# A change to a kernel

A Trainium2 kernel in Tile. Each change is traced through the code before it is run; then its result is given, and at the end why.

## The inputs

From the reference program:

~~~python
D_MODEL = 1024
BATCH = 1
SEQ = 1024
DEPTH = 1
CHUNK = 128
GM_GROUPS = 8
GM_WIDTH = 512
GM_GROUP_DIM = GM_WIDTH // GM_GROUPS
N_HEADS = 8
N_KV_HEADS = 2
HEAD_DIM = 64
Q_PER_KV = N_HEADS // N_KV_HEADS
Q_WIDTH = N_HEADS * HEAD_DIM
KV_WIDTH = N_KV_HEADS * HEAD_DIM
WINDOW = 128
BLOCK = 128
N_BRANCH = 2
D_FF = ((-(-8 * D_MODEL // 3) + 255) // 256) * 256
IN_WIDTH = 2 * GM_WIDTH + Q_WIDTH + 2 * KV_WIDTH + N_BRANCH * D_MODEL
N_MOD = 6
EPS = 1e-6
NEG_INF = -1e30
kernel_name = "hybrid_gmlp_swa_alibi_adaln_encoder"
_drawn_inputs = setup_inputs
def setup_inputs(seed: int = 0) -> dict:
    key = jax.random.key(seed)
    ks = jax.random.split(key, 20)
    f32 = jnp.float32
    def nrm(k, shape, scale):
        return jax.random.normal(k, shape, f32) * scale
    def gain(k, shape):
        return 1.0 + 0.02 * jax.random.normal(k, shape, f32)
    L, D = DEPTH, D_MODEL
    return {
        "x": nrm(ks[0], (BATCH, SEQ, D), 1.0),
        "c": nrm(ks[1], (BATCH, D), 1.0),
        "w_ada": nrm(ks[2], (L, D, N_MOD * D), 0.5 * D ** -0.5),
        "b_ada": nrm(ks[3], (L, N_MOD * D), 0.02),
        "norm1_g": gain(ks[4], (L, D)),
        "w_in": nrm(ks[5], (L, D, IN_WIDTH), D ** -0.5),
        "gm_v_g": gain(ks[6], (L, GM_WIDTH)),
        "gm_w_s": nrm(ks[7], (L, GM_GROUPS, CHUNK, CHUNK), CHUNK ** -0.5),
        "gm_b_s": gain(ks[8], (L, GM_GROUPS, CHUNK)),
        "q_norm_g": gain(ks[9], (L, HEAD_DIM)),
        "k_norm_g": gain(ks[10], (L, HEAD_DIM)),
        "attn_sink": nrm(ks[11], (L, N_HEADS), 0.5),
        "w_a": nrm(ks[12], (L, GM_WIDTH, D), GM_WIDTH ** -0.5),
        "w_b": nrm(ks[13], (L, Q_WIDTH, D), Q_WIDTH ** -0.5),
        "w_o": nrm(ks[14], (L, D, D), D ** -0.5),
        "norm2_g": gain(ks[15], (L, D)),
        "w_ffn_in": nrm(ks[16], (L, D, 2 * D_FF), D ** -0.5),
        "w_ffn_out": nrm(ks[17], (L, D_FF, D), D_FF ** -0.5),
    }
def setup_inputs(seed=0):
    import zlib
    import numpy as np
    out = dict(_drawn_inputs(seed))
    spreads = {}
    factors = {'b_ada': 2.792,
     'norm1_g': 8.0,
     'gm_v_g': 8.0,
     'gm_b_s': 8.0,
     'q_norm_g': 8.0,
     'k_norm_g': 8.0,
     'attn_sink': 8.0,
     'norm2_g': 8.0}
    for name, (base, spread) in spreads.items():
        noise = np.random.default_rng([zlib.crc32(name.encode()), seed]).standard_normal(out[name].shape)
        drawn = base * np.exp(spread * noise) if base else spread * noise
        out[name] = __import__('jax').numpy.asarray(drawn.astype(out[name].dtype))
    for name, factor in factors.items():
        out[name] = (out[name] * factor).astype(out[name].dtype)
    return out
~~~

## The kernel

This version passes the check below. Parts that the changes do not touch are left out, as marked.

~~~python
from contextlib import ExitStack
import concourse.bass as bass
import concourse.tile as tile
from concourse import mybir
from concourse.masks import make_identity
from concourse._compat import with_exitstack
F32 = mybir.dt.float32
F32R = mybir.dt.float32r
BF16 = mybir.dt.bfloat16
AF = mybir.ActivationFunctionType
ALU = mybir.AluOpType
AX = mybir.AxisListType
PSUM = bass.MemoryType.PSUM
P = 128
D = 1024
S = 1024
KT = D // P
HALF = 512
NT = HALF // P
NB = S // P
GW = 512
GROUPS = 8
HD = 64
NH = 8
NKV = 2
QPK = NH // NKV
DFF = 2816
NF = DFF // P
EPS = 1e-6
NEG = -1e30
UNIT = 1024
FA, FB, FC = 2, 1, 4
PLAIN_GATES = 2
ZEROS = (9, 1)
BIAS = 4
# ... lines 36 to 59 left out
):
# ... lines 61 to 63 left out
        def __init__(self, eng):
            self.eng = eng
        def __getattr__(self, name):
            f = getattr(self.eng, name)
            def call(*args, **kw):
                ins = f(*args, **kw)
                if in_order[0]:
                    tc.keep_in_program_order(ins)
                return ins
            return call
    V, A, G, T = (Engine(e) for e in (nc.vector, nc.scalar, nc.gpsimd, nc.tensor))
    pool = lambda name, bufs=1, **kw: tc.tile_pool(name=name, bufs=bufs, **kw)
    const = ctx.enter_context(pool("const"))
    wpool = ctx.enter_context(pool("wpool", 3))
    hpool = ctx.enter_context(pool("hpool", 4))
    mid = ctx.enter_context(pool("mid", 8))
    t2 = ctx.enter_context(pool("t2", 4))
    small = ctx.enter_context(pool("small", 4))
    dram = ctx.enter_context(tc.tile_pool(name="dram", bufs=1, space=bass.MemoryType.DRAM))
    psum = ctx.enter_context(pool("psum", 4, space=PSUM))
    n_names = [0]
    def nm(s):
        n_names[0] += 1
        return f"{s}_{n_names[0]}"
    def mm_bank():
        return psum.tile([P, 512], F32, tag="mm", name=nm("mm"))
    def at_bank():
        return psum.tile([P, 512], F32, tag="at", name=nm("at"))
    def tmp(dt=F32):
        return t2.tile([P, 512], dt, tag="t2", name=nm("t2"))
    def stream(tag):
        return t2.tile([P, 512], F32, tag=tag, name=nm(tag), bufs=2)
    def midt(dt, shape):
        return mid.tile([P, 2048], dt, tag="mid", name=nm("mid")).rearrange(
            "p (a b) -> p a b", a=shape
        )
    def hid():
        return hpool.tile([P, 2048], F32R, tag="h", name=nm("h")).rearrange(
            "p (a b) -> p a b", a=4
        )
    def sm(n, name):
        return small.tile([P, n], F32, tag=name, name=nm(name))
    def load(dst, src):
        tc.keep_in_program_order(nc.sync.dma_start(dst, src))
    def store(dst, src):
        nc.gpsimd.dma_start(dst, src)
    def ordered_store(dst, src):
        tc.keep_in_program_order(nc.gpsimd.dma_start(dst, src))
    def after(ins, prev):
        if prev is not None:
            tc.add_manual_dep(
                ins.ins, prev.ins.name,
                mybir.DependencyInfo(mybir.DependencyClass.NoSync, mybir.DependencyReason.DATA),
                reason="issue order")
        return ins
    def raw_unit(src):
        r = wpool.tile([P, UNIT], F32, tag="raw", name=nm("raw"))
        load(r, src)
        return r
    def unit(src, eng=None, raw=None):
        r = raw if raw is not None else raw_unit(src)
        h = wpool.tile([P, UNIT], F32R, tag="wh", name=nm("wh"))
        l = wpool.tile([P, UNIT], F32R, tag="wl", name=nm("wl"))
        A.copy(h, r)
        (eng or V).tensor_tensor(l, r, h.bitcast(F32), op=ALU.subtract)
        return h, l
    def mm3(out, a, b, first, last):
        T.matmul(out, a[0], b[0], start=first, stop=False)
        T.matmul(out, a[0], b[1], start=False, stop=False)
        T.matmul(out, a[1], b[0], start=False, stop=last)
    ident = const.tile([P, P], F32, tag="ident", name="ident")
    make_identity(nc, ident)
    crow = wpool.tile([P, UNIT], F32, tag="raw", name="crow")[:, :512]
    ones = const.tile([P, P], F32, tag="ones", name="ones")
    V.memset(ones, 1.0)
    zeros = const.tile([P, P], F32R, tag="zeros", name="zeros")
    V.tensor_scalar(zeros, ones, 0.0, None, op0=ALU.mult)
    V.memset(crow, 0.0)
    identr = const.tile([P, P], F32R, tag="identr", name="identr")
    V.tensor_copy(identr, ident)
    nhalf = const.tile([P, 16], F32, tag="nhalf", name="nhalf")
    V.memset(nhalf, -0.5)
    epsc = const.tile([P, 1], F32, tag="epsc", name="epsc")
    V.memset(epsc, EPS)
    cc = const.tile([P, 104], F32, tag="cc", name="cc")
    bada, g1c, g2c, bsT = cc[:, :48], cc[:, 48:56], cc[:, 56:64], cc[:, 64:72]
    ccol, silu_col = cc[:, 72:80], cc[:, 80:88]
    base = const.tile([P, 48], F32, tag="base", name="base")
    def load_cond():
        load(crow[0:2, :], c.rearrange("(a b) -> a b", a=2))
    def silu_rows():
        pcs = [at_bank() for _ in range(2)]
        for i, pc in enumerate(pcs):
            T.matmul(pc, ident[:, i : i + 1].to_broadcast([P, P]), crow, start=True, stop=True)
        return pcs
    def silu_cond(pcs, i0=0):
        for i, pc in enumerate(pcs, i0):
            A.activation(silu_c[:, i * 512 : (i + 1) * 512], pc, AF.Silu)
    mod = const.tile([P, 48], F32, tag="mod", name="mod")
    acc_mod = const.tile([P, 48], F32, tag="acc_mod", name="acc_mod")
    SH1, SC1, GT1, SH2, SC2, GT2 = (8 * i for i in range(6))
    def ada_base():
        for sc, g in ((SC1, g1c), (SC2, g2c)):
            V.scalar_tensor_tensor(out=base[:, sc : sc + 8], in0=bada[:, sc : sc + 8], scalar=1.0,
                                   in1=g, op0=ALU.add, op1=ALU.mult)
        V.tensor_scalar(base[:, GT1:SH2], bada[:, GT1:SH2], 0.5, None, op0=ALU.mult)
# ... lines 170 to 186 left out
    def ada_pair(k):
        r = midt(F32, 2)
        if k > 3:
            load(r.rearrange("p a b -> p (a b)"), w_ada1[k])
        else:
            for i in range(2):
                load(r[:, i, :], w_ada1[k, :, i * D : (i + 1) * D])
        return r
    x1d = dram.tile([D, S], F32, tag="x1d", name="x1d")
    hd = dram.tile([2, D, HALF], F32, tag="hd", name="hd")
    cd = dram.tile([P, D], F32, tag="cd", name="cd")
    pd = dram.tile([2, KT, 2, P, HALF], F32, tag="pd", name="pd")
    md = dram.tile([2, PLAIN_GATES * P, HALF], F32, tag="md", name="md")
    NP = NF // 2
    wS = dram.tile([NP, P, 4 * HALF], F32, tag="wS", name="wS")
    tA = dram.tile([NP, P, 4 * HALF], F32, tag="tA", name="tA")
    tB = dram.tile([NP, P, 4 * HALF], F32, tag="tB", name="tB")
# ... lines 204 to 206 left out
    silu_c = apool.tile([P, D], F32, tag="silu_c", name="silu_c")
    rows = apool.tile([P, GW + 2 * HD + NH], F32, tag="rows", name="rows")
    vgain, gq, gk = rows[:, :GW], rows[:, GW : GW + HD], rows[:, GW + HD : GW + 2 * HD]
    sinkb = rows[:, GW + 2 * HD :]
    gqk = apool.tile([P, HD], F32, tag="gqk", name="gqk")
    nsink = apool.tile([P, NH], F32, tag="nsink", name="nsink")
    bias = apool.tile([P, NH, 384], BF16, tag="bias", name="bias")
    def attention_constants():
        load(rows, rowv.partition_broadcast(P))
        tc.keep_in_program_order(V.scalar_tensor_tensor(
            out=gqk, in0=gq, scalar=HD ** -0.5, in1=gk, op0=ALU.mult, op1=ALU.mult))
        V.tensor_scalar(nsink, sinkb, -1.0, None, op0=ALU.mult)
    def bias_base():
        d0, d1 = tmp()[:, :384], tmp()[:, :384]
        G.iota(d0, pattern=[[1, 384]], base=-P, channel_multiplier=-1,
               allow_small_or_imprecise_dtypes=True)
        V.tensor_scalar(d1, d0, -1.0, None, op0=ALU.mult)
        V.tensor_tensor(d0, d0, d1, op=ALU.max)
        V.tensor_scalar(d1, d0, float(P), NEG, op0=ALU.is_gt, op1=ALU.mult)
        return d0, d1
    def build_bias(d0, d1, heads):
        for h in heads:
            V.scalar_tensor_tensor(
                out=bias[:, h, :], in0=d0, scalar=-(2.0 ** -(h + 1)), in1=d1, op0=ALU.mult,
                op1=ALU.add,
            )
    kbuf = apool.tile([P, 2, NKV, 5 * P], F32R, tag="kbuf", name="kbuf")
    def open_bank(bank, one, zero):
        T.matmul(bank, zero, one.unsqueeze(1).to_broadcast([P, 4, P]), start=True, stop=False)
    def keep_going(bank, one, zero, n):
        for _ in range(n):
            T.matmul(bank, zero, one.unsqueeze(1).to_broadcast([P, 4, P]), start=False, stop=False)
    def rstd(sums, n, r):
        ms = sm(5, "ms")
        V.tensor_scalar(ms[:, :n], sums, 1.0 / D, EPS, op0=ALU.mult, op1=ALU.add)
        G.tensor_tensor(r[:, :n], ms[:, :n], nhalf[:, :n], op=ALU.pow)
    def col_rstd(ss, n, r):
        pt = at_bank()
        for i in range(n):
            T.matmul(pt[:, i : i + 1], ss[:, i * P : (i + 1) * P], ones[:, 0:1], start=True, stop=True)
        rstd(pt[:, :n], n, r)
    def spread(r, n):
        bc = at_bank()
        for i in range(n):
            T.matmul(bc[:, i * P : (i + 1) * P], r[:, i : i + 1].to_broadcast([P, P]), ident,
                     start=True, stop=True)
        return bc[:, : n * P]
    def ss_tile():
        return small.tile([P, 640], F32, tag="ss", name=nm("ss"), bufs=1)
    rcol = [const.tile([P, 5], F32, tag=f"rcol{i}", name=f"rcol{i}") for i in range(4)]
    def sumsq(src, first, ss):
        if first:
            A.activation(ss, src, AF.Square)
        else:
            q = tmp()
            A.activation(q, src, AF.Square)
            V.tensor_tensor(ss, ss, q, op=ALU.add)
    def modulate(src, rb, k, sc, sh, hH, hL, dst):
        shift = mod[:, sh + k : sh + k + 1]
        V.scalar_tensor_tensor(out=dst, in0=src, scalar=mod[:, sc + k : sc + k + 1], in1=rb,
                               op0=ALU.mult, op1=ALU.mult)
        A.activation(hH, dst, AF.Identity, bias=shift)
        V.scalar_tensor_tensor(out=hL, in0=dst, scalar=shift, in1=hH.bitcast(F32),
                               op0=ALU.add, op1=ALU.subtract)
    def split(src, dh, dl, eng=None):
        A.copy(dh, src)
        (eng or V).tensor_tensor(dl, src, dh.bitcast(F32), op=ALU.subtract)
# ... lines 274 to 289 left out
    def v_tile(ps):
        vt = attp.tile([P, 2, P], F32R, tag="vt", name=nm("vt"), bufs=5)
        for h in range(NKV):
            split(ps[:, h * HD : (h + 1) * HD], vt[:, h, h * HD : (h + 1) * HD],
                  vt[:, h, (1 - h) * HD : (2 - h) * HD])
        return vt
    def k_scale(ps, r, kd):
        for h in range(NKV):
            V.scalar_tensor_tensor(
                out=kd[:, h, 0, :], in0=ps[:, h * HD : (h + 1) * HD], scalar=r[:, h : h + 1],
                in1=gqk, op0=ALU.mult, op1=ALU.mult,
            )
        V.tensor_copy(kd[:, :, 1, :], kd[:, :, 0, :])
    def k_transpose(i, kds):
        n = len(kds)
        pt = at_bank()
        for h in range(NKV):
            for a, kd in enumerate(kds):
                o = (h * n + a) * P
                T.transpose(pt[:, o : o + P], kd[:, h].rearrange("p a b -> p (a b)"), ident)
        src = pt[:, : NKV * n * P].rearrange("p (h t) -> p h t", h=NKV)
        cols = slice(i * P, (i + n) * P)
        A.copy(kbuf[:, 0, :, cols], src)
        V.tensor_tensor(kbuf[:, 1, :, cols], src, kbuf[:, 0, :, cols].bitcast(F32), op=ALU.subtract)
    def q_norm(q):
        qq = tmp()
        A.activation(qq, q, AF.Square)
        ms = sm(NH, "qms")
        V.tensor_reduce(out=ms, in_=qq.rearrange("p (h d) -> p h d", d=HD), axis=AX.X, op=ALU.add)
        V.tensor_scalar(ms, ms, 1.0 / HD, EPS, op0=ALU.mult, op1=ALU.add)
        r = sm(NH, "qrs")
        G.tensor_tensor(r, ms, nhalf[:, :NH], op=ALU.pow)
        return r
    def q_mult(q, r):
        q3 = q.rearrange("p (h d) -> p h d", d=HD)
        V.tensor_tensor(q3, q3, r.unsqueeze(2).to_broadcast([P, NH, HD]), op=ALU.mult)
    def q_split(q):
        q3 = q.rearrange("p (h d) -> p h d", d=HD)
        out = []
        for g in range(2):
            qg = q3[:, g * 4 : g * 4 + 4, :]
            qhl = attp.tile([P, 512], F32R, tag="pt", name=nm("qhl"), bufs=6)
            q4 = qhl.rearrange("p (h a d) -> p h a d", a=2, d=HD)
            split(qg, q4[:, :, 0, :], q4[:, :, 1, :])
            out.append(qhl)
        return out
    def q_transpose(qhls, qdst):
        for g, qhl in enumerate(qhls):
            pt = at_bank()
            for j in range(4):
                T.transpose(pt[:, j * P : (j + 1) * P].bitcast(F32R),
                            qhl[:, j * P : (j + 1) * P], identr)
            A.copy(qdst[:, g * 4 : g * 4 + 4, :], pt.rearrange("p (h t) -> p h t", t=P))
    def window(b, koff):
        lo = max(b - 1, 0)
        hi = min(b + 1, NB - 1)
        return lo - koff, hi - lo + 1, (lo - b + 1) * P
    act = [None]
    def scores(b, koff, kv, qs):
# ... lines 349 to 353 left out
        for j in range(QPK):
# ... lines 355 to 358 left out
            lb = attp.tile([P, 384], F32, tag="lb", name=nm("lb"), bufs=8)[:, :n]
# ... lines 360 to 365 left out
    def exps(lbs, nmx, es, kv):
        V.tensor_tensor(es, sinkb[:, kv * QPK : (kv + 1) * QPK], nmx, op=ALU.add)
        den = sm(QPK, "den")
        for j in range(QPK):
            act[0] = after(A.activation(lbs[j], lbs[j], AF.Exp, bias=nmx[:, j : j + 1], scale=-1.0,
                                        accum_out=den[:, j : j + 1]), act[0])
        act[0] = after(A.activation(es, es, AF.Exp), act[0])
        return den
    def normalise(lbs, es, den):
        V.tensor_tensor(den, den, es, op=ALU.add)
        V.reciprocal(den, den)
        for j in range(QPK):
            V.tensor_scalar(lbs[j], lbs[j], den[:, j : j + 1], None, op0=ALU.mult)
    def transposed(lbs):
        pts = []
        for c in range(0, lbs[0].shape[-1], P):
            pt = at_bank()
            for j in range(QPK):
                T.transpose(pt[:, j * P : (j + 1) * P], lbs[j][:, c : c + P], ident)
            pH = attp.tile([P, 512], F32R, tag="pt", name=nm("pH"), bufs=6)
            pL = attp.tile([P, 512], F32R, tag="pt", name=nm("pL"), bufs=6)
            split(pt, pH, pL)
            pts.append((pH, pL))
        return pts
# ... lines 390 to 404 left out
    EARLY = 6
# ... lines 406 to 408 left out
    def open_ffn():
        apool_ctx.close()
        fp = ffn_ctx.enter_context(pool("ffn"))
        fps.append(fp)
        for part in range(2):
            t = fp.tile([P, 2048], F32R, tag=f"b22{'hl'[part]}", name=nm("first"))
            firsts[part] = t
    def first_unit(i):
        r = raw_unit(w_gate[EARLY - 2 + i])
        h, l = (firsts[p][:, i * UNIT : (i + 1) * UNIT] for p in range(2))
        A.copy(h, r)
        V.tensor_tensor(l, r, h.bitcast(F32), op=ALU.subtract)
        return h, l
# ... lines 422 to 443 left out
    def ada_next(n, row=None):
        for i in range(n):
            col = ada_queue.pop(0)
            if row is None or i:
                r = raw_unit(w_ada2[col - GT1])
            else:
                r = fps[0].tile([P, UNIT], F32, tag="ru", name=nm("ru"))
                load(r, w_ada2[col - GT1])
            ada_late(r, col, silu_c if row is None else row)
    def ada_load():
        r = midt(F32, 2)
        for i in range(2):
            col = ada_queue.pop(0)
            load(r[:, i, :], w_ada2[col - GT1])
            ada_loaded.append((r[:, i, :], col))
    def halo_mod(xh, k):
        A.activation(xh[:, k, :], xh[:, k, :], AF.Identity, scale=mod[:, SC1 + k : SC1 + k + 1],
                     bias=mod[:, SH1 + k : SH1 + k + 1])
    def x_rows(hf, k):
        return xB[k * P : (k + 1) * P, :] if hf else xA[:, k * HALF : (k + 1) * HALF]
    def half(hf):
        base = hf * NT
        koff = 0 if hf == 0 else NT - 1
        if hf == 0:
# ... lines 468 to 482 left out
            wq0, wk0 = (wpool.tile([P, UNIT], F32, tag="raw", name=nm("raw")) for _ in range(2))
# ... lines 484 to 500 left out
            def square_dve(k):
                V.tensor_tensor(sq[k], xt[k], xt[k], op=ALU.mult)
            def column_sums(q, last=False):
                for i in range(NT):
                    T.matmul(total[:, i * P : (i + 1) * P], q[:, i * P : (i + 1) * P], ones,
                             start=False, stop=last and i == NT - 1)
# ... lines 507 to 527 left out
            wq, wk = ([wpool.tile([P, UNIT], F32R, tag=x, name=nm(x)) for x in ("wh", "wl")]
# ... lines 529 to 557 left out
        for k in range(KT):
            if hf == 0:
# ... lines 560 to 567 left out
                def low_part(w, w0, cs):
                    V.tensor_tensor(w[1][:, cs], w0[:, cs], w[0][:, cs].bitcast(F32), op=ALU.subtract)
# ... lines 570 to 591 left out
                def halo_four(b):
                    V.tensor_tensor(xh[:, b, :], xh[:, b, :],
                                    tot4[:, P : 2 * P].unsqueeze(1).to_broadcast([P, 4, P]), op=ALU.mult)
                    for a in range(b.start, b.stop):
                        halo_mod(xh, a)
                    A.copy(hl4[:, b, :], xh[:, b, :])
                def halo_low(b):
                    V.tensor_tensor(hl4[:, b.start + KT : b.stop + KT, :], xh[:, b, :],
                                    hl4[:, b, :].bitcast(F32), op=ALU.subtract)
                def halo_products(b, wk):
                    for a in range(b.start, b.stop):
                        o = (a % 4) * 256
                        mm3(kps[NT], (hl4[:, a, :], hl4[:, KT + a, :]),
                            [w[:, o : o + 256] for w in wk], a == 0, a == KT - 1)
# ... lines 606 to 612 left out
                if src is not None:
                    raw = raw_unit(src)
                    w_next = [wpool.tile([P, UNIT], F32R, tag=x, name=nm(x)) for x in ("wh", "wl")]
# ... lines 616 to 713 left out
        for b in range(3):
            w = 512 if hf == 0 and b < 2 else 256
            r = attp.tile([P, 512], F32, tag="pt", name=nm("kraw"), bufs=6)
# ... lines 717 to 719 left out
        def v_product(k):
            wv = wvs[k // 2]
            o = (k % 2) * 512
            for t in range(NT):
                cols = slice(t * P, (t + 1) * P)
                mm3(vps[t], (hH[k // 4][:, k % 4, cols], hL[k // 4][:, k % 4, cols]),
                     (wv[0][:, o : o + 512], wv[1][:, o : o + 512]), k == 0, k == KT - 1)
# ... lines 727 to 732 left out
        def prepare(eng=G):
            if srcs:
                units.append(unit(srcs.pop(0), eng))
        def begin_unit():
            r = raw_unit(srcs.pop(0))
            h, l = (wpool.tile([P, UNIT], F32R, tag=x, name=nm(x)) for x in ("wh", "wl"))
            A.copy(h, r)
            units.append((h, l))
            return lambda: V.tensor_tensor(l, r, h.bitcast(F32), op=ALU.subtract)
        def prepare_due():
            for _ in range(due[0]):
                prepare()
            due[0] = 0
        def gate_part(wg, pg, ks):
            for k in ks:
                kc = slice(k * P, (k + 1) * P)
                mm3(pg, (wg[0][:, kc], wg[1][:, kc]),
                    (hH[k // 4][:, k % 4, :], hL[k // 4][:, k % 4, :]), k == 0, k == KT - 1)
        def gate(wg):
            pg = mm_bank()
            gate_part(wg, pg, range(KT))
            return pg
        def u_filler(k, ts):
            wu = units[k // 2]
            if not ups:
                ups.extend(mm_bank() for _ in range(NT))
            o = (k % 2) * 512
            for t in ts:
# ... lines 761 to 768 left out
        def gate_filler(i, ks):
            if ks[0] == 0:
                gates0.append(mm_bank())
            gate_part(units[4 + i], gates0[i], ks)
            if ks[-1] == KT - 1 and i < 2:
                due[0] += 1
        fillers = [(u_filler, k, (t, t + 1)) for k in range(KT) for t in (0, 2)]
        fillers += [(gate_filler, i, (k, k + 1)) for i in range(4) for k in range(0, KT, 2)]
        def fill(n):
            for _ in range(n):
                if fillers:
                    f = fillers.pop(0)
                    f[0](*f[1:])
# ... lines 782 to 793 left out
        kdt = mid.tile([P, 2048], F32, tag="mid", name=nm("kd")).rearrange(
# ... lines 795 to 814 left out
        def q_step(s):
            i, kv = work[s]
            return scores(base + i, koff, kv, qs[i // 2][:, (i % 2) * 8 : (i % 2) * 8 + 8, :])
# ... lines 818 to 904 left out
        def gate_act(pg):
            sg = tmp()
            A.activation(sg, pg, AF.Tanh, scale=0.5)
            return sg
# ... lines 909 to 920 left out
        for d in range(KT):
# ... lines 922 to 983 left out
            if d == 4:
                h_next.extend([[hid(), hid()], [hid(), hid()]])
            if d in (2, 3):
                ada_next(2)
# ... lines 988 to 995 left out
    Q = HALF
    def fpt(name):
        return fps[0].tile([P, 2048], F32R, tag=name, name=nm(name)).rearrange("p (a b) -> p a b", a=4)
    def split_low(src, h, l):
        V.tensor_tensor(l, src, h.bitcast(F32), op=ALU.subtract)
    def split2(src, h, l):
        A.copy(h, src)
        split_low(src, h, l)
    def pool_dma(dst, src):
        nc.gpsimd.dma_start(dst, src)
    def dma(dst, src):
        nc.sync.dma_start(dst, src)
    def wtiles(n=UNIT):
        h = wpool.tile([P, UNIT], F32R, tag="wh", name=nm("wh"))
        l = wpool.tile([P, UNIT], F32R, tag="wl", name=nm("wl"))
        return h[:, :n], l[:, :n]
    gblk = {}
    tokens, tokens_late, tokens_raw = [], [], []
    def tokens_begin():
        x0, x1, m0, m1 = (midt(F32, 4) for _ in range(4))
        tokens_raw.extend(((m0, 1, 0), (x0, 0, 0), (x1, 0, 1), (m1, 1, 1)))
        shift = lambda k: mod[:, SH1 + k : SH1 + k + 1]
        (t1h, t1l), (t2h, t2l), (b22h, b22l) = ((fpt(f"{n}h"), fpt(f"{n}l")) for n in ("tt1", "tt2", "b22"))
        gblk.update(T1=(t1h, t1l), T2=(t2h, t2l), B22=(b22h, b22l))
        def low(name, src, k):
            h, l = gblk[name]
            V.tensor_tensor(l[:, k, :], src[:, k, :], h[:, k, :].bitcast(F32), op=ALU.subtract)
        def t1_sum(k):
            V.tensor_tensor(x0[:, k, :], m0[:, k, :], x0[:, k, :], op=ALU.subtract)
            A.copy(t1h[:, k, :], x0[:, k, :])
        def t2_sum(k):
            V.scalar_tensor_tensor(out=x0[:, k, :], in0=x1[:, k, :], scalar=shift(k + 4),
                                   in1=x0[:, k, :], op0=ALU.add, op1=ALU.add)
            A.copy(t2h[:, k, :], x0[:, k, :])
            A.activation(b22h[:, k, :], x1[:, k, :], AF.Identity, bias=shift(k + 4))
        def t34_sum(q, k):
            m = (m0, m1)[q]
            V.scalar_tensor_tensor(out=m[:, k, :], in0=x0[:, k, :], scalar=shift(k + 4 * q),
                                   in1=m[:, k, :], op0=ALU.subtract, op1=ALU.subtract)
        def t34_split(name, m, k):
            if k == 0:
                gblk[name] = (midt(F32R, 4), midt(F32R, 4))
            A.copy(gblk[name][0][:, k, :], m[:, k, :])
        def b22_low(k):
            V.scalar_tensor_tensor(out=b22l[:, k, :], in0=x1[:, k, :], scalar=shift(k + 4),
                                   in1=b22h[:, k, :].bitcast(F32), op0=ALU.add, op1=ALU.subtract)
# ... lines 1042 to 1058 left out
    def run_tokens(n):
        for _ in range(n):
            if tokens:
                tokens.pop(0)()
    GD = range(PLAIN_GATES, KT)
    ga_raw, gb_raw, gunits = {}, {}, {}
    gsum = []
    def load_ga(d):
        if d < KT:
            ga_raw[d] = raw_unit(w_ga[d])
    def load_gb(d):
        if d < KT:
            gb_raw[d] = raw_unit(w_gb[d])
    def gate_sums(d, u):
        if d < KT:
            if not gsum:
                gsum.append(fps[0].tile([P, UNIT], F32, tag="ru", name="gsum"))
# ... lines 1076 to 1084 left out
    def gate_source(d, u):
        return (ga_raw[d], gsum[0], gsum[0], gb_raw[d][:, Q:])[u] if u else ga_raw[d]
    def gate_high(d, u):
        if d < KT:
            gunits[d, u] = wtiles(UNIT if u < 3 else Q)
            A.copy(gunits[d, u][0], gate_source(d, u))
    def gate_low(d, u):
        if d < KT:
            split_low(gate_source(d, u), *gunits[d, u])
            if u == 3:
                load_ga(d + 2)
    STEPS = ((0, 0, "B11", "a", True), (0, 1, "B21", "b", True), (1, 0, "T2", "a", False),
             (1, 1, "T1", "c", True), (2, 1, "T3", "a", False), (2, 0, "B22", "c", False),
             (3, 0, "T4", "a", False))
    def multiply(w, part, t, o, first):
        for k in range(4):
            ks = slice(part * Q + k * P, part * Q + (k + 1) * P)
            h, l = w[0][:, ks], w[1][:, ks]
            x, y = t[0][:, k, :], t[1][:, k, :]
            for j, (p, q) in enumerate(((h, x), (h, y), (l, x))):
                T.matmul(o, p, q, start=first and k + j == 0, stop=k == 3 and j == 2,
                         skip_group_check=True)
    def gate_products(hH, hL):
# ... lines 1108 to 1110 left out
        def load_p(d):
            out = {}
            if d < KT:
                for hf in (0, 1):
                    for g in (0, 1):
                        t = out[hf, g] = stream("xs" if hf else "hs")
                        load(t, pd[hf, d, g])
            return out
        def merge(s, p):
            V.scalar_tensor_tensor(out=s, in0=s, scalar=1.0, in1=p, op0=ALU.add, op1=ALU.mult)
        run_tokens(99)
        tokens.extend(tokens_late)
        run_tokens(4)
        ps = load_p(GD[0])
# ... lines 1125 to 1153 left out
                    gate_high(d + 1, 0)
                elif i == 5:
                    merge(c22, ps[0, 1])
                elif i == 6:
                    gate_high(d + 1, 1)
                    merge(v, ps[0, 0])
                    V.tensor_tensor(merged[0][d // 4][:, d % 4, :], v, c22, op=ALU.add)
                    if d == KT - 1:
                        split(merged[0][1][:, 3, :], mH[1][:, 3, :], mL[1][:, 3, :])
                    gate_low(d + 1, 1)
                run_tokens((0, 4, 4, 4, 0, 0, 0)[i])
                if d == KT - 1:
                    if i == 2:
                        mH, mL = [hid(), hid()], [hid(), hid()]
                    if i in (2, 3, 5):
                        for k in ((0, 1), (2, 3, 4), (), (5, 6))[i - 2]:
                            split(merged[0][k // 4][:, k % 4, :], mH[k // 4][:, k % 4, :],
                                  mL[k // 4][:, k % 4, :])
                    if i == 4:
                        wo_units.append(unit(w_o[0]))
                    if i == 6:
                        wo_units.append(unit(w_o[1]))
                if (d, i) == (GD[0], 5):
                    for hf in range(2):
                        merged.append([midt(F32, 4), midt(F32, 4)])
                        pool_dma(merged[hf][0][:, :PLAIN_GATES, :],
                                 md[hf].rearrange("(a p) t -> p a t", p=P))
                if i == 1:
                    V.tensor_tensor(s, bank, s, op=ALU.add)
                    A.activation(s, s, AF.Tanh, scale=0.5)
                elif i == 4:
                    V.tensor_tensor(c22, bank, c22, op=ALU.add)
                    A.activation(c22, c22, AF.Tanh, scale=-0.5)
                    gate_low(d + 1, 0)
                elif i == 5:
                    V.tensor_tensor(v, bank, v, op=ALU.add)
                    A.activation(v, v, AF.Tanh, scale=0.5)
                elif i == 6:
                    c21 = tmp()
                    A.activation(c21, bank, AF.Tanh, scale=-0.5)
                    merge(c21, ps[1, 1])
                    V.tensor_tensor(merged[1][d // 4][:, d % 4, :], s, c21, op=ALU.add)
                    ps = load_p(d + 1)
        in_order[0] = False
        return (mH, mL), merged[1]
    wo_units = []
    def out_projection(hf, m, m_next):
        mH, mL = m
        if hf == 1:
            h2[0] = [[hid(), hid()], [hid(), hid()]]
            dst = h2[0]
            x1B.extend([midt(F32, 4), midt(F32, 4)])
            h2m.extend([midt(F32, 4), midt(F32, 4)])
        else:
            out = [[midt(F32R, 4), midt(F32R, 4)] for _ in range(2)]
            cond = midt(F32, 2)[:, 0, :]
            load(cond, cd)
        ss = ss_tile()[:, :HALF]
        def second_norm(k):
            xk = stream("hs")
            load(xk, x1d[k * P : (k + 1) * P, :HALF])
            hi, lo = (t[k // 4][:, k % 4, :] for t in dst)
            modulate(xk, rb, k, SC2, SH2, hi, lo, h2m[k // 4][:, k % 4, :])
        for d in range(KT):
            wo = wo_units.pop(0)
            if d + 2 < KT:
                wo_units.append(unit(w_o[d + 2]))
            elif hf == 0:
                wo_units.append(unit(w_o[d + 2 - KT]))
            elif d == KT - 1:
                raw1 = raw_unit(w_gate[1])
                raw2.append(raw_unit(w_gate[2]))
            if hf == 1 and d == 6:
                early.append(unit(w_gate[0], V))
            in_order[0] = hf == 0 and d < 2 or hf == 1 and d > 5
            if hf == 1 and d in (2, 5):
                early.append(first_unit(d // 3))
            xr = stream("xs")
            load(xr, x_rows(hf, d))
            pw = mm_bank()
            for k in range(KT):
                kc = slice(k * P, (k + 1) * P)
                mm3(pw, (wo[0][:, kc], wo[1][:, kc]),
                    (mH[k // 4][:, k % 4, :], mL[k // 4][:, k % 4, :]), k == 0, k == KT - 1)
            if hf == 1:
                if d == 0:
                    col_rstd(sums[0], NT, rcol[2])
                elif d == 1:
                    rb = spread(rcol[2], NT)
                for k in ((), (0,), (1, 2), (3,), (4, 5), (6,), (7,), ())[d]:
                    second_norm(k)
            else:
                ada_next((0, 0, 2, 2, 2, 2, 0, 0)[d], cond)
                split(m_next[d // 4][:, d % 4, :], out[0][d // 4][:, d % 4, :],
                      out[1][d // 4][:, d % 4, :])
            x1 = tmp() if hf == 0 else x1B[d // 4][:, d % 4, :]
            V.scalar_tensor_tensor(out=x1, in0=pw, scalar=mod[:, GT1 + d : GT1 + d + 1], in1=xr,
                                   op0=ALU.mult, op1=ALU.add)
            sumsq(x1, d == 0, ss)
            store(x1d[d * P : (d + 1) * P, hf * HALF : (hf + 1) * HALF], x1)
            if hf == 1 and d == KT - 1:
                early.append(unit(None, V, raw1))
        in_order[0] = False
        sums.append(ss)
        if hf == 0:
            return out
    half(0)
    m = gate_products(*half(1))
    m = out_projection(0, *m)
    out_projection(1, m, None)
    fp = fps[0]
    B11, B21 = ((h2[0][0][q], h2[0][1][q]) for q in range(2))
    T1, T2 = ((fpt(f"{n}h"), fpt(f"{n}l")) for n in ("tt1", "tt2"))
    RG, RU, U = {}, {}, {}
    a22 = []
    def gate_raw(f):
        r = wpool.tile([P, UNIT], F32, tag="raw", name=nm("raw"))
        dma(r, w_gate[f])
        return r
    def load_gate(f):
        if f < NF:
            RG[f] = gate_raw(f)
        else:
            fetch(f - NF)
    def load_up(f):
        if f < NF:
            RU[f] = ups[f % 2]
            dma(RU[f], w_up[f])
    def prep(f, u, part):
        g, r = RG[f], RU.get(f)
        if part == 0:
            if u == 1:
                V.tensor_tensor(ws[:, Q:], r[:, :Q], r[:, Q:], op=ALU.add)
                V.scalar_tensor_tensor(out=ws[:, :Q], in0=ws[:, Q:], scalar=-1.0, in1=g[:, :Q],
                                       op0=ALU.mult, op1=ALU.subtract)
            elif u == 2:
                V.tensor_tensor(ws[:, Q:], g[:, :Q], r[:, :Q], op=ALU.add)
                V.tensor_tensor(ws[:, :Q], g[:, Q:], ws[:, :Q], op=ALU.subtract)
            U[f, u] = wtiles(UNIT if u < 3 else Q)
            A.copy(U[f, u][0], (g, ws, ws, a22[0] if f == 0 else r[:, Q:])[u])
            return
        h, l = U[f, u]
        V.tensor_tensor(l, (g, ws, ws, a22[0] if f == 0 else r[:, Q:])[u], h.bitcast(F32), op=ALU.subtract)
        if u == 2:
            load_gate(f + 3)
        if u == 3 and f or (f, u) == (0, 2):
            load_up(f + 2)
    BLK = {"B11": B11, "B21": B21, "T1": T1, "T2": T2}
    banks, keep, hidden = {}, {}, {}
    def product(f, i):
        u, part, t, b, first = STEPS[i]
        t = BLK[t]
        if first:
            banks[f, b] = mm_bank() if b == "a" and f % 6 > 1 else at_bank()
        multiply(U[f, u], part, t, banks[f, b], first)
    def hidden_tiles(f):
        e, t = divmod(f, 2)
        if e not in hidden:
            hidden[e] = [mid.tile([P, 2048], F32, tag="mid", name=nm("hid"))]
        o = hidden[e][0]
        return [o[:, i * Q : (i + 1) * Q] for i in (2 * t, 2 * t + 1)]
    def evict(f, i):
        a, b, c = (banks.get((f, x)) for x in "abc")
        e, t = divmod(f, 2)
        if i == 0:
            keep[f, "s"] = stream("hs") if f in (4, 5) else tmp()
            A.copy(keep[f, "s"], a)
        elif i == 1:
            s = keep[f, "s"]
            V.tensor_tensor(s, b, s, op=ALU.add)
            A.activation(s, s, AF.Silu)
        elif i == 2:
            keep[f, "v"] = hidden_tiles(f)[0] if f == 1 else stream("xs")
            A.copy(keep[f, "v"], a)
        elif i == 3:
            keep[f, "c"] = hidden_tiles(f)[1] if f == 1 else stream("xs")
            A.copy(keep[f, "c"], c)
        elif i == 4:
            V.tensor_tensor(keep[f, "c"], a, keep[f, "c"], op=ALU.add)
        elif i == 5:
            v = keep[f, "v"]
            V.tensor_tensor(v, c, v, op=ALU.add)
            A.activation(v, v, AF.Silu)
        else:
            o = hidden_tiles(f)
            for t, x, y in ((o[1], keep[f, "c"], keep[f, "v"]), (o[0], a, keep[f, "s"])):
                V.scalar_tensor_tensor(out=t, in0=x, scalar=-1.0, in1=y, op0=ALU.mult, op1=ALU.mult)
    later = []
    def run_later(n):
        for _ in range(n):
            if later:
                later.pop(0)()
    def hidden_sums(f):
        e, t = divmod(f, 2)
        if t == 0:
            hidden[e].append(mid.tile([P, 2048], F32, tag="mid", name=nm("hid")))
        o, n = hidden[e]
        b = [o[:, i * Q : (i + 1) * Q] for i in range(4)]
        d = [n[:, i * Q : (i + 1) * Q] for i in range(4)]
        if t == 0:
            later.append(lambda: V.tensor_tensor(d[0], b[0], b[1], op=ALU.subtract))
            return
        pool_dma(tA[e], o)
        later.append(lambda: V.scalar_tensor_tensor(out=d[1], in0=d[0], scalar=-1.0, in1=b[3],
                                                    op0=ALU.mult, op1=ALU.subtract))
        later.append(lambda: V.tensor_tensor(d[2], b[3], b[1], op=ALU.subtract))
        later.append(lambda: (V.scalar_tensor_tensor(out=d[3], in0=d[1], scalar=-1.0, in1=b[2],
                                                     op0=ALU.mult, op1=ALU.subtract),
                              pool_dma(tB[e], n)))
    wo_raw = {}
    def load_out(e):
        wo_raw[e] = mid.tile([P, 2048], F32, tag="mid", name=nm("wo"))
        for t in range(2):
            pool_dma(wo_raw[e][:, t * UNIT : (t + 1) * UNIT], w_out[2 * e + t])
    def out_sums(e, part):
        w = wo_raw[e]
        a11, a21, a12, a22 = (w[:, i * Q : (i + 1) * Q] for i in range(4))
        out, a, b = ((a22, a21, a22), (a21, a11, a21), (a11, a22, a11), (a12, a11, a12))[part]
        V.tensor_tensor(out, a, b, op=ALU.add)
        if part == 3:
            pool_dma(wS[e], w)
    X0, X1 = x1B
    SHA = lambda k: mod[:, SH2 + k : SH2 + k + 1]
    chain = []
    def scaled(x, k, col, rb):
        V.scalar_tensor_tensor(out=x[:, k, :], in0=x[:, k, :], scalar=mod[:, SC2 + col : SC2 + col + 1],
                               in1=rb, op0=ALU.mult, op1=ALU.mult)
    def low(src, t, k):
        V.tensor_tensor(t[1][:, k, :], src, t[0][:, k, :].bitcast(F32), op=ALU.subtract)
    def t1_sum(k):
        V.tensor_tensor(X0[:, k, :], h2m[0][:, k, :], X0[:, k, :], op=ALU.subtract)
        A.copy(T1[0][:, k, :], X0[:, k, :])
    def t2_sum(k):
        V.scalar_tensor_tensor(out=X0[:, k, :], in0=X1[:, k, :], scalar=SHA(k + 4),
                               in1=X0[:, k, :], op0=ALU.add, op1=ALU.add)
        A.copy(T2[0][:, k, :], X0[:, k, :])
    def t34_sum(q, k):
        m = h2m[q][:, k, :]
        V.scalar_tensor_tensor(out=m, in0=X0[:, k, :], scalar=SHA(k + 4 * q), in1=m,
                               op0=ALU.subtract, op1=ALU.subtract)
        A.copy(BLK[("T3", "T4")[q]][0][:, k, :], m)
    def b22_low(k):
        t = BLK["B22"]
        V.scalar_tensor_tensor(out=t[1][:, k, :], in0=X1[:, k, :], scalar=SHA(k + 4),
                               in1=t[0][:, k, :].bitcast(F32), op0=ALU.add, op1=ALU.subtract)
    def b22_high(k):
        A.activation(BLK["B22"][0][:, k, :], X1[:, k, :], AF.Identity, bias=SHA(k + 4))
    def chain_12(rb):
        for k in range(4):
            chain.append(lambda k=k: scaled(X0, k, k, rb))
            chain.append(lambda k=k: t1_sum(k))
            chain.append(lambda k=k: scaled(X1, k, k + 4, rb))
            if k:
                chain.append(lambda k=k: low(X0[:, k - 1, :], T2, k - 1))
            chain.append(lambda k=k: low(X0[:, k, :], T1, k))
            chain.append(lambda k=k: t2_sum(k))
        chain.append(lambda: low(X0[:, 3, :], T2, 3))
    def chain_rest():
        def new_block(name):
            BLK[name] = (midt(F32R, 4), midt(F32R, 4))
        BLK["B22"] = (fpt("b22h"), fpt("b22l"))
        for name, q in (("T3", 0), ("T4", 1)):
            for k in range(4):
                chain.append(lambda k=k, q=q, name=name: (k or new_block(name), t34_sum(q, k)))
                if k:
                    chain.append(lambda k=k, q=q, name=name:
                                 low(h2m[q][:, k - 1, :], BLK[name], k - 1))
            chain.append(lambda q=q, name=name: low(h2m[q][:, 3, :], BLK[name], 3))
    def run_chain(n):
        for _ in range(n):
            if chain:
                chain.pop(0)()
    AHEAD = {(2, 0): 1, (3, 0): 1, (3, 1): 1, (4, 0): 1, (4, 1): 1}
    FIRST = {(0, 3): (4, (), 0), (1, 3): (4, (0, 1), 0), (0, 2): (0, (2, 3), 0), (1, 2): (2, (), 1),
             (0, 4): (2, (), 1), (0, 5): (2, (), 0), (1, 4): (2, (), 2), (1, 5): (0, (), 2),
             (0, 6): (0, (), 2), (1, 6): (0, (), 2)}
    order = [(0, 1), (0, 2), (1, 1), (1, 2), (0, 3), (1, 3)]
    order += [(f, u) for f in range(2, NF) for u in range(1 if f < EARLY else 0, 4)]
    steps = list(FIRST) + [(f, i) for f in range(2, NF) for i in range(2 if f < EARLY else 0, 7)]
    place = {fu: n for n, fu in enumerate(order)}
    parts = [(fu, p) for fu in order for p in range(2)]
    done = [0]
    def prepare(to, n=99):
        while n and done[0] < min(len(parts), 2 * to + 2):
            (f, u), p = parts[done[0]]
            prep(f, u, p)
            done[0] += 1
            n -= 1
    def out_row(e, t, d):
        return w_out[2 * e + t][:, d * Q : (d + 1) * Q]
    def blk(x, i):
        return lambda e: x[e][:, i * Q : (i + 1) * Q]
    OUT = (
        (lambda e: out_row(e, 0, 0), blk(tA, 0), 1, True),
        (lambda e: out_row(e, 1, 0), blk(tA, 2), 1, False),
        (blk(wS, 1), blk(tB, 2), 0, True),
        (lambda e: out_row(e, 1, 1), blk(tB, 3), 0, False),
        (blk(wS, 3), blk(tB, 0), 1, True),
        (blk(wS, 0), blk(tB, 1), 1, False),
        (blk(wS, 2), blk(tA, 3), 1, False),
    )
    work = [(i, e) for i in range(7) for e in range(NP)]
    raws, ready = {}, {}
    outp = []
    def fetch(n):
        if n < len(work):
            i, e = work[n]
            if outp:
                r = outp[0].tile([P, UNIT], F32, tag="raw2", name=nm("raw2"))
            else:
                r = wpool.tile([P, UNIT], F32, tag="raw", name=nm("raw"))
            raws[n] = r
            dma(r[:, :Q], OUT[i][0](e))
            dma(r[:, Q:], OUT[i][1](e))
    def split_step(n):
        if n < len(work):
            if n % 5 < 3:
                ready[n] = wtiles()
            else:
                ready[n] = [outp[0].tile([P, UNIT], F32R, tag=f"o{x}", name=nm(f"o{x}"), bufs=2)
                            for x in "hl"]
            split2(raws[n], *ready[n])
    with tc.manual_schedule():
        U[4, 0], U[5, 0], U[0, 0], U[1, 0] = early
        buf = mid.tile([P, 2048], F32, tag="mid", name=nm("ws"))
        ws, ups = buf[:, :UNIT], (buf[:, UNIT:], fp.tile([P, UNIT], F32, tag="ru", name="ru"))
        g3 = gate_raw(3)
        load_gate(0)
        load_up(0)
        load_up(1)
        product(0, 0)
        U[2, 0] = wtiles()
        split2(raw2[0], *U[2, 0])
        evict(0, 0)
        load_gate(1)
        product(0, 1)
        col_rstd(sums[1], NT, rcol[3])
        evict(0, 1)
        U[3, 0] = wtiles()
        split2(g3, *U[3, 0])
        load_gate(2)
        product(1, 0)
        rb = spread(rcol[3], NT)
        evict(1, 0)
        a22.append(ss_tile()[:, :Q])
        dma(a22[0], w_up[0][:, Q:])
        prepare(0, 1)
        chain_12(rb)
        for f in range(1, EARLY):
            for i in range(2):
                if (f, i) == (1, 0):
                    continue
                product(f, i)
                run_chain(2)
                evict(f, i)
                run_chain(1)
                prepare(2, AHEAD.get((f, i), 0))
        run_chain(99)
        chain_rest()
        for f, i in steps:
            product(f, i)
            u = place[f, STEPS[i][0]]
            if (f, i) == (NF - 1, 4):
                split_step(0)
            copies = f > 1 and i in (0, 2, 3)
            if copies:
                evict(f, i)
            if f < 2:
                ops, rows, n = FIRST[f, i]
                copies = i == 2
                if copies:
                    evict(f, i)
                prepare(99, min(n, 1))
                run_chain(ops)
                for k in rows:
                    b22_high(k)
                for k in range(4) if (f, i) == (0, 2) else ():
                    b22_low(k)
                prepare(99, max(n - 1, 0))
            else:
                prepare(u + 2, 1)
            if not copies:
                evict(f, i)
            if 1 < f < EARLY or f > 1 and i == 6:
                prepare(u + 2, 1)
            if i == 6:
                hidden_sums(f)
            elif f > 2:
                run_later(1)
            if f >= EARLY:
                e, p = divmod(7 * (f - EARLY) + i, 10)
                if e < NP and p == 0:
                    load_out(e)
                if e < NP and p == 5:
                    later.extend(lambda e=e, p=p: out_sums(e, p) for p in range(4))
            if (f, i) == (NF - 1, 5):
                split_step(1)
        ffn_ctx.close()
        outp.append(ctx.enter_context(pool("outp", 9)))
        run_later(99)
        for n in range(3, 12):
# ... lines 1555 to 1559 left out
        def load_acc(q, hf):
            acc[q][hf] = midt(F32, 4)
            pool_dma(acc[q][hf], x1d[q * HALF : (q + 1) * HALF, hf * HALF : (hf + 1) * HALF]
                .rearrange("(a p) t -> p a t", p=P))
        def load_first_acc(d):
            if d == 0:
                acc[0][0] = midt(F32, 4)
            dma(acc[0][0][:, d, :], x1d[d * P : (d + 1) * P, :HALF])
        def put(q, hf, d, cs=slice(0, Q)):
            (dma if (q, hf) == (0, 1) else pool_dma)(
                outT[(4 * q + d) * P : (4 * q + d + 1) * P, hf * HALF + cs.start : hf * HALF + cs.stop],
                acc[q][hf][:, d, cs])
# ... lines 1572 to 1593 left out
        def finish_rest(i, d):
            if i == 3:
                o = acc[0][1][:, d, :]
                V.scalar_tensor_tensor(out=o, in0=c1[:, d, :], scalar=mod[:, GT2 + d : GT2 + d + 1],
                                       in1=o, op0=ALU.mult, op1=ALU.add)
            elif i == 5:
                for x in (e4, e7):
                    V.tensor_tensor(x[:, d, :], last5[d], x[:, d, :], op=ALU.add)
        def second_row(d):
            for hf, x in enumerate((e4, e7)):
                o = acc[1][hf][:, d, :]
                V.scalar_tensor_tensor(out=o, in0=x[:, d, :], scalar=ngt[:, d : d + 1], in1=o,
                                       op0=ALU.mult, op1=ALU.add)
                put(1, hf, d)
# ... lines 1608 to 1610 left out
        def step_mm(n, d, cs=slice(0, Q), out=None):
            i, e = work[n]
            _, _, b, first = OUT[i]
            o = sets[b][d] if out is None else out
            opens = first and e == 0 if out is None else e == NP - 2
            w = ready[n]
            ds, ts = slice(d * P, (d + 1) * P), slice(Q + cs.start, Q + cs.stop)
            for j, (p, q) in enumerate(((0, 0), (0, 1), (1, 0))):
                T.matmul(o[:, cs], w[p][:, ds], w[q][:, ts], start=opens and j == 0,
                         stop=e == NP - 1 and j == 2, skip_group_check=True)
        sets = {}
        for n, (i, e) in enumerate(work):
# ... lines 1623 to 1641 left out
            if 8 <= n < 24 and n % 2 == 0:
                r = wpool.tile([P, UNIT], F32, tag="raw", name=nm("raw"))
# ... lines 1644 to 1666 left out
    def ft(w):
        k, n = w.shape
        return w.reshape(k // 128, 128, n // 128, 128).transpose(2, 1, 0, 3).reshape(n // 128, 128, k)
    def tm(w, kk):
        k, n = w.shape
        return w.reshape(k // 128 // kk, kk, 128, n).transpose(0, 2, 1, 3).reshape(-1, 128, kk * n)
    def col(v):
        return v.reshape(-1, 128).T
# ... lines 1675 to 1708 left out
def kernel(**inputs):
# ... lines 1710 to 1716 left out
    for name, a in _layout(inputs).items():
        arrays[f"in_{name}_dram"] = a
        args.append(nc.dram_tensor(f"in_{name}_dram", a.shape, _mybir.dt.from_np(a.dtype), kind="ExternalInput").ap())
    args.append(nc.dram_tensor("out_0_dram", (1024, 1024), _mybir.dt.float32, kind="ExternalOutput").ap())
# ... lines 1721 to 1726 left out
~~~

## The check

Each version is built for the chip and then run in the instruction-level simulator with its race detector on. The run must end, and the outputs must be finite and agree with the reference within bounds. A version can fail by a data race, a semaphore race, a deadlock, NaN or inf, wrong values, a read of memory that it has not written, or a refusal by the build. The simulator fills memory that was never written with NaN and refuses most reads of bytes that still belong to an earlier tile. Tile gives a tile its slot at its first write; tiles of one tag take their slots in the order in which the code first writes them, while other ready work may be reordered; a deadlock over slots is found when the kernel is built.

## Change 1, to the kernel above

~~~diff
--- before.py
+++ after.py
@@ -1351,6 +1351,8 @@
         b = [o[:, i * Q : (i + 1) * Q] for i in range(4)]
         d = [n[:, i * Q : (i + 1) * Q] for i in range(4)]
         if t == 0:
+            if f < NF - 2:
+                later.extend([lambda: None] * 1)
             later.append(lambda: V.tensor_tensor(d[0], b[0], b[1], op=ALU.subtract))
             return
         pool_dma(tA[e], o)
~~~

### Trace

1. The diff has one hunk, in `hidden_sums`, in the branch `t == 0`. For an even `f` below `NF - 2` = 20 (f = 0, 2, ..., 18) one `lambda: None` goes into `later` ahead of the `d[0]` subtraction. No tile, bank, shape or index changes. What moves is the pop time of later entries: writes of the "hid" tiles (tag "mid"), `out_sums` on "wo" tiles, and the DMAs to `tB` and `wS`.

2. Legality: `run_later` does `later.pop(0)()`, and calling a lambda that returns None is fine. It emits no instruction. The queue stays FIFO, so d0, d1, d2, d3 of one pair keep their order. Each closure holds its own `b`, `d`, `o`, `n` from its own call.

3. The suspicion that matters: can the delay keep a "mid" tile alive past the point where another tile needs its slot? The tag has 8 slots, and under `manual_schedule` a slot that only a later instruction on the waiting first write's own engine frees would be a deadlock. Long-lived holders once f > 2 are `ws` (1), T3 (2) and T4 (2), with X0, X1 and h2m last used by (1,4). That leaves 3 slots for o(e), n(e) and wo(e). o(e) is first written by `evict` (e=0 at (1,3), otherwise (2e,6)); n(e) by d0(e); wo(e) by `load_out`.

4. First trips, pops happening only for f > 2 and i != 6. After (2,6) the queue is [noop, d0(0), d1, d2, d3(0), noop, d0(1)] with o0 and o1 live: 2. f=3 has four pops (i=2..5): noop, d0, d1, d2; n0 makes 3. Before the change d3(0) fell at (3,5); now it falls at (4,2), freeing o0 and n0, so 1. At (4,4) d0(1) gives 2. `evict(4,6)` writes o2: 3. At (5,3) d3(1) frees o1, n1: 1. At (5,5) d0(2): 2. At (6,0) d1(2) pops, then `load_out(0)`: 3. At (6,2) d3(2) frees two: 1.

5. Middle trips. (6,6) writes o3: 2. f=7 pops the four `out_sums(0)` at i=0..3; the last issues the `wS` DMA, and only after that, in the same step, `load_out(1)` runs: still 2. d0(3) at (7,5): 3. d3(3) at (8,2): 1. `evict(8,6)` then `load_out(2)` (index 20): o4, wo1, wo2 = 3. (9,0) finishes `out_sums(1)`: 2. d0(4) at (9,2): 3. (10,2) pops the last `out_sums(2)` before `load_out(3)`: 3. d3(4) at (10,5): 1, before `evict(10,6)`.

6. Further on: f=11 has d0(5) at i=1 (3 live), and `out_sums(3)` ends at i=5 before `load_out(4)`. (13,1) ends `out_sums(4)` before `load_out(5)`, and d0(6) at (13,3) gives 3. (14,2) frees o6, n6; `load_out(6)` at (14,4) and o7 make 3. (15,0) frees wo5, then d0(7): 3. (16,0) swaps wo6 for wo7: 3; d3(7) at (16,3): 1. (17,3) swaps wo7 for wo8; d0(8) at (17,5): 3. At (18,6) wo8, o9, wo9: 3. (19,0) frees wo8, d0(9): 3. (20,2) swaps wo9 for wo10: 3; d3(9) at (20,5) leaves 1 before o10.

7. Last trip: f=20 gets no no-op. The queue holds d0(10) only after (20,6); (21,0) pops it, then `out_sums(10)` drains at i=1..4. (21,6) leaves three entries, which `run_later(99)` takes. The count never exceeds 3, so slots close.

8. Can the GpSimd DMA queue block itself? Each `load_out` waits only for work that the code issues earlier, so no cycle forms.

9. DRAM readers: `fetch(0..2)` from `load_gate(f + 3)` at f = 19..21 reads `w_out` rows and `tA`, whose DMA `pool_dma(tA[e], o)` is not queued in `later`. `tB` and `wS` are read by later work items, after `run_later(99)` in code order, and Tile tracks those dependencies. Readers of o are moved, but o is not rewritten after `evict(2e+1,6)`, so d1..d3 see the same bytes.

10. VectorE instructions keep operands and count; only positions shift, and Tile supplies the waits. PSUM is not touched. Part of the tail is left out, but it starts from the same drained queue. The riskiest new access is o2's first write at `evict(4,6)`, now closer to d3(0); d3(0) at (4,2) closes it. The forecast is a pass.

Verdict before the run: it passes the check (chance of passing: 93 in 100).

### Result

The version passed the check.

## Why change 1 passed

A near version deadlocked:

~~~text
DeadlockException: Deadlock detected!
Tile wo_1305_7348 (needed by I-7349, InstDMACopy from kernel.py::1005) is waiting for a slot of tag 'mid' of pool 'mid' (bufs=8); all of that tag's slots are held by hid_1290_7236, hid_1291_7240, mid_1143_6013, mid_1144_6014, mid_1151_6084, mid_1152_6085, wo_1283_7164, ws_1102_5730.
Tile raw_1330_7540 (needed by I-7541, InstDMACopy from kernel.py::1007) is waiting for a slot of tag 'raw' of pool 'wpool' (bufs=3); all of that tag's slots are held by raw_1279_7140, raw_1297_7275, raw_1313_7408.
If the tiles on a line above must be live at the same time, raise bufs= for their tag or give some of them another tag.
[cut]
~~~

From that version to this one:

~~~diff
--- before.py
+++ after.py
@@ -1353,5 +1353,5 @@
         if t == 0:
             if f < NF - 2:
-                later.extend([lambda: None] * 2)
+                later.extend([lambda: None] * 1)
             later.append(lambda: V.tensor_tensor(d[0], b[0], b[1], op=ALU.subtract))
             return
~~~

The place nearest to breaking is `load_out(4)` at (11,5). The rule is in the code and the message: tag 'mid' has 8 slots. `ws` holds one, and T3 and T4 hold four, so one o, one n and one "wo" tile fill the rest. Each later "wo" write needs a slot released earlier in the scheduled order.

With one no-op, f = 11 pops the no-op at i=0, d0(5) at i=1 and the four `out_sums(3)` entries at i=2 to 5. The last one issues `pool_dma(wS[e], w)` inside `run_later(1)`, which stands above `load_out(e)` in the same step. So wo3 is handed over and the count stays 3. The same exact swap occurs at (10,2), (16,0) and (20,2).

The near version's `* 2` uses i=0 and i=1 for no-ops. d0(5) moves to i=2, `out_sums(3)` gets only three pops, and at (11,5) o5, n5, wo3 are all live while the entry that would release wo3 comes later. Its message shows this population: a "wo" tile waits while two `hid`, four `mid`, one `wo` and `ws` hold the tag. The message prints no e, but replaying the pops with two no-ops gives (11,5) as the first "wo" write that finds no slot, so the waiting tile is wo4. The `raw` line is likely a consequence.

On a chip. No chip run of this version is shown, and a pass in the simulator leaves that open.

The trace in hindsight. The forecast was right. No count in it is false, but step 10 names the wrong place as the riskiest: before `evict(4,6)`, d3(0) at (4,2) has three pops to spare, while the last `out_sums(3)` entry before `load_out(4)` at (11,5) has none. Step 6 decided it: "`out_sums(3)` ends at i=5 before `load_out(4)`" recounts correctly, as do the swaps at (10,2), (16,0) and (20,2) and the maximum of 3. The trace did not say that the margin there is zero pops, so that a second no-op would break it. The result settles steps 8 and 10 for the built program: the GpSimd DMA queue does not block itself, and the tail with left-out lines is not disturbed.

To carry over. When a change delays entries in a hand-run queue under `tc.manual_schedule()`, replay the pops against each first write of a tile whose slots those entries release. Check whether the last releasing pop still precedes it, at the full points above all.
